# Transformer layer with paged forgetting and block attention, convolution and feed-forward

A Trainium2 kernel in raw Bass, and a series of changes to it. Each change is traced through the code, then its result is given.

The kernel streams weights through four `raw` buffers, which the scalar engine rounds into `w_h` and the vector engine completes with a remainder in `w_l`, so that the tensor engine can form products from high and low parts. The `ADA1` chunks give modulation rows that scale the inputs into `rows`, which are transposed into features and projected. Key and value tiles, forget-gate sums and prompt attention over `2 * HEADS` heads follow, with the `ADA2` chunks interleaved between heads, and later the paged units and the feed-forward part run. All products land in eight banks of the tensor `ps`. Five engine programs run side by side, and counted semaphores such as `raw_in`, `lo_made`, `w_used`, `ada_made` and `ps_ready` order every reuse of a buffer or bank.

## The inputs

The reference program's inputs, by name, type and shape:

~~~text
x_prompt: float32 [1, 256, 1024]
x_sample: float32 [8, 8, 1024]
cache_fox_k: float32 [1, 80, 128, 6, 64]
cache_fox_v: float32 [1, 80, 128, 6, 64]
cache_fox_logf: float32 [1, 80, 128, 6]
cache_moba_k: float32 [1, 80, 128, 6, 64]
cache_moba_v: float32 [1, 80, 128, 6, 64]
state_conv: float32 [1, 8, 2, 256]
state_ffn: float32 [1, 8, 2, 5632]
page_table: int32 [8, 8]
c_prompt: float32 [1, 1024]
c_sample: float32 [8, 1024]
w_ada: float32 [1, 1024, 6144]
b_ada: float32 [1, 6144]
w_in: float32 [1, 1024, 3078]
b_f: float32 [1, 6]
conv_w: float32 [1, 3, 256]
w_o: float32 [1, 1024, 1024]
ln1_g: float32 [1, 1024]
ln1_b: float32 [1, 1024]
w_up: float32 [1, 1024, 5632]
ffn_conv_w: float32 [1, 3, 5632]
ffn_conv_b: float32 [1, 5632]
w_down: float32 [1, 2816, 1024]
ln2_g: float32 [1, 1024]
ln2_b: float32 [1, 1024]
~~~

## The kernel

This version passes the check below. Parts that the changes do not touch are left out, as marked.

~~~python
from contextlib import ExitStack
import numpy as np
import concourse.bass as bass
from concourse import mybir
F32 = mybir.dt.float32
F32R = mybir.dt.float32r
I32 = mybir.dt.int32
ALU = mybir.AluOpType
ACT = mybir.ActivationFunctionType
AX = mybir.AxisListType
P = 128
D = 1024
KD = D // P
TP, SEQS, TS = 256, 8, 8
TSA = SEQS * TS
TOK = TP + TSA
HEADS, HD = 6, 64
AW = HEADS * HD
PAIRS = HEADS // 2
CW = D // 4
PAST, PAGE = 1024, 128
PAGES = PAST // PAGE
POOL = 80
DFF = 2816
FT = DFF // P
MBLK, NBLK = 256, PAST // 256
NEG = -1.0e30
SCALE = HD ** -0.5
ALPHA = 2.0 ** 0.25
EPS = 1e-5
BP = SEQS // 2
ROWS = 112
CH = 256
BLK = D // CH
N_ADA1, N_ADA2 = 2 * BLK, 4 * BLK
N_IN, N_O, N_UP, N_DOWN = 12, KD // 2, FT, FT // 2
CHB = KD * CH * 4
AT_IN = N_ADA1
AT_ADA2 = AT_IN + N_IN
AT_O = AT_ADA2 + N_ADA2
AT_UP = AT_O + N_O
AT_DOWN = AT_UP + N_UP
CB, CC, CX, FQ, FK, FV, MQ, MK, MV = 0, 2, 4, 6, 9, 12, 15, 18, 21
N_PROJ = 24
MIXED = [0, 1, 6, 7, 8, 15, 16, 17]
C_IDENT, C_SELTOK = 0, 128
C_EARLY = C_SELTOK + 2 * P
C_TRI, C_ONES, C_DIAG, C_ALIBI = (C_EARLY + P * i for i in range(4))
C_SELB = C_ALIBI + 256
C_PAGEM = C_SELB + 128
C_FOXNEW = C_PAGEM + PAGES
C_MOBANEW = C_FOXNEW + BP * TSA
C_MOBAPAST = C_MOBANEW + BP * TSA
C_SCAN = C_MOBAPAST + PAST
C_RANK = C_SCAN + TOK
C_ALL = C_RANK + NBLK
def slopes():
    return 2.0 ** (-8.0 * np.arange(1, HEADS + 1) / HEADS)
# ... lines 59 to 96 left out
    def __init__(self, eng, sem):
        self.eng, self.sem, self.start, self.turn, self.per, self.k = eng, sem, 0, 0, 0, 0
    def link(self, instruction):
        self.k += 1
        instruction.then_inc(self.sem, 1)
        self.eng.wait_ge(self.sem, self.turn * self.per + (self.start + self.k))
    def enter(self, turn, per):
        self.turn, self.per, self.k = turn, per, 0
    def close(self, turns):
        assert self.k == self.per
        self.start, self.turn, self.per, self.k = self.start + turns * self.per, 0, 0, 0
class Chunk:
    def __init__(self, base, turn, k):
        self.j = turn * 4 + k
        self.n = turn * 4 + (base + k)
        self.raw, self.slot = (base + k) % 4, (base + k) % 2
        self.loads = turn + ((base + k) // 4 + 1)
        self.base, self.turn, self.k = base, turn, k
    def before(self):
        return Chunk(self.base, self.turn, self.k - 1) if self.k else Chunk(self.base, self.turn - 1, 3)
def ring(eng, base, count, step, done=0):
    turns = count // 4
    def turn(i, frm=0):
        for k in range(frm, 4):
            step(Chunk(base, i, k))
# ... lines 122 to 127 left out
class Ada:
    def __init__(self, a):
        self.a = a
        self.late = a >= N_ADA1
        j = a - N_ADA1 if self.late else a
        self.chunk = Chunk(AT_ADA2 if self.late else 0, j // 4, j % 4)
        self.part, self.block = (a // BLK, a % BLK) if self.late else (a % 2, a // 2)
        self.column = self.part * D + self.block * CH
        self.bank, self.spread_bank, self.back = (5, 6, 1) if self.late else (a % 2, 2 + a % 2, 2)
ADA1 = [Ada(a) for a in range(N_ADA1)]
ADA2 = [Ada(a) for a in range(N_ADA1, N_ADA1 + N_ADA2)]
ADA_HEADS = 2 * HEADS - 1
WITH_HEAD = [range(min(N_ADA2 * n // ADA_HEADS, N_ADA2), min(N_ADA2 * (n + 1) // ADA_HEADS, N_ADA2))
             for n in range(2 * HEADS)]
def after(eng, semaphore, count):
    if not isinstance(count, int) or count > 0:
        eng.wait_ge(semaphore, count)
EVACS = "AAAAAAVVAVAV" + "VAV"
BEFORE = {"A": 8, "V": 4}
PER = {e: EVACS.count(e) for e in "AV"}
def evacs(stage, position, engine):
    return stage * PER[engine] + (BEFORE[engine] + EVACS[:position + 1].count(engine))
def build(nc, a, o):
    ctx = ExitStack()
    with ctx:
        sem = lambda n: ctx.enter_context(nc.semaphore(n))
        place = [1152]
        def region(size):
            at = place[0]
            place[0] += -(-size // 32) * 32
            return at
        def sb(name, shape, dt=F32, at=None):
            if at is None:
                at = region(int(np.prod(shape[1:])) * 4)
            return nc.alloc_sbuf_tensor_at(name, shape, dt, offset=at)
# ... lines 163 to 174 left out
        B = region(4 * CH * 4)
# ... lines 176 to 184 left out
        H = region(2 * KD * TOK * 4)
# ... lines 186 to 195 left out
        T = region(12096)
# ... lines 197 to 206 left out
        R = region(8 * CHB)
# ... lines 208 to 213 left out
        XS = N_PROJ * TOK * 4
        X = region(56320)
# ... lines 216 to 228 left out
        M = X + 56320 - 16384
        region(32768)
        mods = sb("mods", [P, 6, 2, D], at=M)
        ff_last = sb("ff_last", [P, 44, 32], at=M + 16384)
        ln_gb2 = sb("ln2_g_b", [P, 2, D], at=M + 16384 + 5632)
        SH_A, SC_A, GT_A, SH_F, SC_F, GT_F = range(6)
        ps = ctx.enter_context(nc.psum_tensor("ps", [P, 8, 512], F32))
        psf = ps[:, :, :].rearrange("p b c -> p (b c)")
        ident = const[:, C_IDENT:C_IDENT + P]
        token_tiles = [(kv, kind, tt) for kv in (k_tok, v_tok) for kind in range(2) for tt in range(3)]
        NT = [P, P, TSA]
        PR = [0, 0, 1]
        const_in, tables_in, x_in, c_in, small_in = (
            sem(n) for n in ("const_in", "tables_in", "x_in", "c_in", "small_in"))
        bias_in = [sem(f"bias_in{i}") for i in range(4)]
        bias_zeroed, state_zeroed, state_in, lf_in = sem("bias_zeroed"), sem("state_zeroed"), sem("state_in"), sem("lf_in")
        raw_in = [sem(f"raw_in{i}") for i in range(4)]
        hi_made, lo_made, w_used = sem("hi_made"), sem("lo_made"), sem("w_used")
        silu_made, ct_ready, ct_copied, ch_hi, ch_lo = (
# ... lines 248 to 287 left out
        def raw_k(c):
            return raw[c.raw][:, :].rearrange("p (k c) -> p k c", k=KD)
        def hi_lo(c):
            return (w[c.slot][:, :].rearrange("p (k c) -> p k c", k=KD) for w in (w_h, w_l))
        def load_logf(eng, n):
            page = eng.value_load(pages[0:1, n:n + 1], min_val=0, max_val=POOL - 1)
            eng.dma_start(lf_rows[n:n + 1, :], a["cache_fox_logf"][0, bass.ds(page, 1)]
                          .rearrange("o s h -> o (s h)")).then_inc(lf_in, 16)
        block = ctx.enter_context(nc.Block())
        @block.sync
        def _(sp):
# ... lines 299 to 302 left out
            def slot_free(c):
                after(sp, lo_made, c.n - 3)
            def load_ada(d):
                c = d.chunk
                slot_free(c)
                for k in (0, 4):
                    sp.dma_start(raw_k(c)[:, k:k + 4, :],
                                 w_ada[:, k:k + 4, d.column:d.column + CH]).then_inc(raw_in[c.raw], 16)
                after(sp, ada_made, d.a - 3)
                sp.dma_start(b_ada[d.a % 4][0:9, :], a["b_ada"][:, d.column:d.column + CH].to_broadcast([9, CH]))\
                    .then_inc(bias_in[d.a % 4], 16)
            for d in ADA1[:2]:
                load_ada(d)
            sp.dma_start(xt[:, 0:2, :], a["x_prompt"].rearrange("g (t p) d -> p (g t) d", p=P)).then_inc(x_in, 16)
            sp.dma_start(xt[0:TSA, 2, :], a["x_sample"].rearrange("b t d -> (b t) d")).then_inc(x_in, 16)
            for d in ADA1[2:]:
                load_ada(d)
            def other_loads():
                sp.dma_start(const[:, C_EARLY:C_ALL], a["const"][:, C_EARLY:C_ALL]).then_inc(tables_in, 16)
                sp.wait_ge(state_zeroed, 1)
                for g in range(4):
                    for at, n, src in ((0, 16, a["state_ffn"].rearrange("l b r (t g j) -> g (l b r) t j", g=4, j=32)),
                                       (16, 3, a["ffn_conv_w"].rearrange("l w (t g j) -> g (l w) t j", g=4, j=32)),
                                       (19, 1, a["ffn_conv_b"].rearrange("l (t g j) -> g l t j", g=4, j=32))):
                        sp.dma_start(state_raw[32 * g + at:32 * g + at + n, 0:44, :], src[g]).then_inc(state_in, 16)
                    for at, n, src in ((0, 16, a["state_conv"].rearrange("l b r (t g j) -> g (l b r) t j", g=4, j=32)),
                                       (16, 3, a["conv_w"].rearrange("l w (t g j) -> g (l w) t j", g=4, j=32))):
                        sp.dma_start(state_raw[32 * g + at:32 * g + at + n, 44:46, :], src[g]).then_inc(state_in, 16)
            some = SEQS * PAGES // 2 // (N_IN - 4)
            for j in range(N_IN):
# ... lines 333 to 337 left out
                if j == 0:
                    sp.dma_start(b_f[:, :], a["b_f"].rearrange("l h -> h l")).then_inc(small_in, 16)
                    sp.dma_start(pages[:, :], a["page_table"].rearrange("b (o p) -> o (b p)", o=1))\
                        .then_inc(small_in, 16)
# ... lines 342 to 348 left out
            def page_numbers(bp):
                return [[sp.value_load(pages[0:1, bass.ds(bp * (2 * PAGES) + (par * PAGES + page), 1)],
                                       min_val=0, max_val=POOL - 1) for page in range(PAGES)] for par in range(2)]
            def page_of(cache, number):
                return cache[0, bass.ds(number, 1)].rearrange("o s h d -> (o s) (h d)")
# ... lines 354 to 369 left out
            def store_new():
                sp.wait_ge(toka_moved, 6)
                sp.wait_ge(tokv_moved, 6)
                for src, kind, po, so in ((v_tok, 0, "fv_p", "fv_s"), (v_tok, 1, "mv_p", "mv_s"),
                                             (k_tok, 0, "fk_p", "fk_s"), (k_tok, 1, "mk_p", "mk_s")):
                    sp.dma_start(o[po].rearrange("l g (t p) h d -> p (l g t) (h d)", p=P),
                                  src[:, kind, 0:2, :]).then_inc(kv_stored, 16)
                    sp.dma_start(o[so].rearrange("l b t h d -> (l b t) (h d)"), src[0:TSA, kind, 2, :])\
                        .then_inc(kv_stored, 16)
                sp.wait_ge(logft_moved, 1)
                for tt in range(2):
                    sp.dma_start(o["lf_p"][0, 0, tt * P:tt * P + P, :], lf_out[:, tt, :]).then_inc(stored, 16)
                sp.dma_start(o["lf_s"].rearrange("l b t h -> (l b t) h"), lf_out[0:TSA, 2, :]).then_inc(stored, 16)
            def store_conv():
                sp.wait_ge(convlast_made, 1)
                for g in range(4):
                    for at, n, dst in ((0, 16, o["conv_s"]), (16, 2, o["conv_p"])):
                        sp.dma_start(dst.rearrange("l b r (t g j) -> g (l b r) t j", g=4, j=32)[g],
                                      conv_last_t[32 * g + at:32 * g + at + n, :, :]).then_inc(stored, 16)
# ... lines 389 to 396 left out
            numbers = page_numbers(0)
            sp.wait_ge(ht_ready, BLK)
            sp.wait_ge(kv_stored, 16 * 8)
            load_v(0, 0, numbers)
            sp.wait_ge(w_used, AT_O)
            load_k(0, 0, numbers)
            sp.wait_ge(ada_made, N_ADA1 + N_ADA2)
            sp.dma_start(ln_g[:, :], a["ln1_g"].to_broadcast([P, D])).then_inc(g_b_in, 16)
            sp.dma_start(ln_b[:, :], a["ln1_b"].to_broadcast([P, D])).then_inc(g_b_in, 16)
# ... lines 406 to 429 left out
            def load_up(c):
                slot_free(c)
                for m in range(2):
                    sp.dma_start(raw_k(c)[:, :, m * P:m * P + P],
                                 w_up[:, :, bass.ds(c.j * P + m * DFF, P)]).then_inc(raw_in[c.raw], 16)
            ring(sp, AT_UP, N_UP, load_up)
            sp.wait_ge(hl_made, BLK + 6)
            sp.dma_start(ln_gb2[:, 0, :], a["ln2_g"].to_broadcast([P, D])).then_inc(ln_in, 16)
            sp.dma_start(ln_gb2[:, 1, :], a["ln2_b"].to_broadcast([P, D])).then_inc(ln_in, 16)
# ... lines 439 to 454 left out
        def _(pe):
            mm = pe.matmul
            def product(out, lhs, rhs, start, stop):
                mm(out, lhs[0], rhs[0], start=start, stop=False)
                mm(out, lhs[0], rhs[1], start=False, stop=False)
                return mm(out, lhs[1], rhs[0], start=False, stop=stop)
# ... lines 461 to 466 left out
            def ada(d):
                c = d.chunk
                pe.wait_ge(lo_made, c.n + 1)
                after(pe, ada_made, d.a + 1 - d.back)
                for half, w in enumerate(hi_lo(c)):
                    for k in range(KD):
                        t = mm(ps[0:18, d.bank, 0:CH], ch[:, k, :], w[:, k, :],
                               start=half == 0 and k == 0, stop=half == 1 and k == KD - 1)
                t.then_inc(w_used, 1)
            def spread(d):
                pe.wait_ge(ada_made, d.a + 1)
                after(pe, mods_made, d.a + 1 - d.back)
                for m in range(2):
                    at = C_SELTOK + m * P
                    t = mm(ps[:, d.spread_bank, m * CH:m * CH + CH], const[0:18, at:at + P], ada_row[d.a % 2][:, :],
                           start=True, stop=True)
                t.then_inc(ex_ready, 1)
            def block_to_features(b):
                pe.wait_ge(rows_made, b + 1)
                after(pe, hl_made, b - 1)
                for kk in range(2):
                    k = 2 * b + kk
                    for tt in range(3):
                        t = pe.transpose(ps[:, 4 + k % 4, tt * P:tt * P + NT[tt]],
                                         rows[0:NT[tt], tt, k * P:k * P + P], ident[0:NT[tt], 0:NT[tt]])
                t.then_inc(ht_ready, 1)
            for d in ADA1:
                ada(d)
                if d.a:
                    spread(ADA1[d.a - 1])
                if d.a % 2 and d.a >= 5:
                    block_to_features((d.a - 5) // 2)
            spread(ADA1[-1])
            block_to_features(BLK - 2)
            block_to_features(BLK - 1)
            def to_features():
                for tt in range(3):
                    if tt:
                        pe.wait_ge(rows_made, BLK + tt)
                    else:
                        pe.wait_ge(row0_made, 1)
                    for half in range(2):
                        for k in range(4):
                            kk = 4 * half + k
                            t = pe.transpose(ps[:, 2 * tt + half, k * P:k * P + NT[tt]],
                                             ln_rows[0:NT[tt], tt, kk * P:kk * P + P], ident[0:NT[tt], 0:NT[tt]])
                        t.then_inc(ht_ready, 1)
            h = (h_h, h_l)
            def product_tiles(c, bank, count_before):
                hi, lo = hi_lo(c)
                for m in range(2):
# ... lines 518 to 521 left out
                    t.then_inc(w_used if m else tile_ready, 1)
            pe.wait_ge(hl_made, BLK)
            def in_step(c):
                pe.wait_ge(lo_made, c.n + 1)
                product_tiles(c, 2 * c.raw, 0)
            ring(pe, AT_IN, N_IN, in_step)
            pe.wait_ge(tile_moved, N_PROJ - 2)
            pe.wait_ge(lf_in, 16 * SEQS * PAGES)
            for hh in range(HEADS):
                t = pe.transpose(ps[:, 1, 64 * hh:64 * hh + 64], lf_rows[:, hh:PAGE * HEADS:HEADS], ident[0:64, 0:64])
            t.then_inc(lft_ready, 1)
            def tokens(n):
                at, tt = (FK, MK, FV, MV)[n // 3], n % 3
                after(pe, (toka_moved, tokv_moved)[n % 2], (n - 2) // 2)
                for p in range(PAIRS):
                    t = pe.transpose(ps[0:NT[tt], 4 + n % 4, p * P:p * P + P],
                                     proj[:, at + p, tt * P:tt * P + NT[tt]], ident)
                t.then_inc(tok_ready, 1)
            pe.wait_ge(tile_moved, N_PROJ)
            for n in range(4):
                tokens(n)
            pe.wait_ge(wff_lo, 1)
            for k in range(KD):
                t = product(ps[0:HEADS, 0, 0:TOK], [wff_h[:, k, :], wff_l[:, k, :]], [x[:, k, :] for x in h],
                            k == 0, k == KD - 1)
            t.then_inc(ff_ready, 1)
            for n in range(4, 12):
                tokens(n)
            pe.wait_ge(tables_in, 16)
            pe.wait_ge(lfsum_made, 1)
            for bp in range(BP):
                out = ps[:, 3, bp * P:bp * P + P]
                flat = [lf_sum[:, n, 2 * bp:2 * bp + 2, :].rearrange("p b c -> p (b c)") for n in range(2)]
                mm(out, flat[0], const[:, C_TRI:C_TRI + P], start=True, stop=False)
                t = mm(out, flat[1], const[:, C_ONES:C_ONES + P], start=False, stop=True)
            t.then_inc(suffix_ready, 1)
            pe.wait_ge(logf_made, 1)
            for tt in range(3):
                t = pe.transpose(ps[0:NT[tt], 2, 8 * tt:8 * tt + HEADS], forget[:, 1, tt * P:tt * P + NT[tt]],
                                 ident[0:HEADS, 0:HEADS])
            t.then_inc(logft_ready, 1)
            pe.wait_ge(cum_made, 1)
            pe.wait_ge(toka_moved, 6)
            pe.wait_ge(tokv_moved, 6)
            def prompt_scores(n):
                kind, hh = n // HEADS, n % HEADS
                q, k = ((FQ, FK), (MQ, MK))[kind]
                r = slice(HD * (hh % 2), HD * (hh % 2) + HD)
                for qt, at in ((0, 0), (1, P)):
                    keys = P * (qt + 1)
                    out = ps[:, n % 2, at:at + keys]
                    t = mm(out, proj[r, q + hh // 2, qt * P:qt * P + P], proj[r, k + hh // 2, 0:keys],
                           start=True, stop=kind == 1)
                    if kind == 0:
                        t = mm(out, const[0:HEADS, C_IDENT + hh:C_IDENT + hh + 1].to_broadcast([HEADS, P]),
                               ncum[:, 0:keys], start=False, stop=True)
                t.then_inc(ps_ready, 1)
            def with_ada(chunks):
                for i in chunks:
                    ada(ADA2[i])
                    if i:
                        spread(ADA2[i - 1])
            prompt_scores(0)
            prompt_scores(1)
            for n in range(2 * HEADS):
                kind, hh = n // HEADS, n % HEADS
                with_ada(WITH_HEAD[n][:1])
                if n == 0:
                    pe.wait_ge(suffix_made, 1)
                    pe.wait_ge(logft_moved, 1)
                pe.wait_ge(pnorm_made, n + 1)
                after(pe, ppt_moved, n - 1)
                base = 384 * (n % 2)
                for b, at in enumerate((0, P, 2 * P)):
                    t = pe.transpose(ps[:, 2 + n % 2, b * P:b * P + P], probs[:, base + at:base + at + P], ident)
                t.then_inc(ppt_ready, 1)
                if n + 2 < 2 * HEADS:
                    prompt_scores(n + 2)
                with_ada(WITH_HEAD[n][1:])
                pe.wait_ge(ppt_moved, n + 1)
                if hh % 2 == 0:
                    after(pe, py_moved, n // 2 - 1)
                bank, r = 4 + 3 * ((n // 2) % 2), HD * (hh % 2)
                pt = probs_t[:, 3 * (n % 2):3 * (n % 2) + 3, :]
                mm(ps[r:r + HD, bank, 0:TP], v_tok[:, kind, 0, HD * hh:HD * hh + HD],
                   pt[:, 0:2, :].rearrange("p a b -> p (a b)"), start=True, stop=True)
                t = mm(ps[r:r + HD, bank, P:TP], v_tok[:, kind, 1, HD * hh:HD * hh + HD], pt[:, 2, :],
                       start=False, stop=True, skip_group_check=True)
                if hh % 2:
# ... lines 611 to 618 left out
            def first_free(position):
                if position >= 3:
                    e = EVACS[position - 3]
                    pe.wait_ge(moved_a if e == "A" else moved_v, EVACS[:position - 2].count(e))
# ... lines 623 to 702 left out
            pe.wait_ge(py_moved, HEADS)
            pe.wait_ge(mods_made, N_ADA1 + N_ADA2)
            transpose_k(None, 0)
            def units(bp, first, last):
# ... lines 707 to 745 left out
            to_features()
            pe.wait_ge(hl_made, BLK + 6)
            def up_step(c):
                pe.wait_ge(lo_made, c.n + 1)
                product_tiles(c, 2 * c.raw, N_PROJ)
            ring(pe, AT_UP, N_UP, up_step)
            pe.wait_ge(tile_moved, N_PROJ + 2 * N_UP)
            x = (act_h, act_l)
            project_step(Chunk(AT_DOWN, 0, 0), x, 0, True, False)
# ... lines 755 to 763 left out
        def _(act):
            cp = ACT.Copy
            do = act.activation
            link = Chain(act, act_link).link
            def round_hi(c, n):
                act.wait_ge(raw_in[c.raw], c.loads * 32)
                after(act, w_used, c.n - 1)
                do(w_h[c.slot][:, 0:n], raw[c.raw][:, 0:n], cp).then_inc(hi_made, 1)
# ... lines 772 to 776 left out
            def ada_mods(d):
                act.wait_ge(ex_ready, d.a + 1)
                do(mods[:, d.part, :, d.block * CH:d.block * CH + CH],
                   ps[:, d.spread_bank, :].rearrange("p (a c) -> p a c", a=2), cp,
                   bias=0.0 if d.part in (SH_A, SH_F) else 1.0).then_inc(mods_made, 1)
            def block_hi(b):
                act.wait_ge(ht_ready, b + 1)
                do(h_h[:, 2 * b:2 * b + 2, :], ps[:, 4 + 2 * b % 4:6 + 2 * b % 4, 0:TOK], cp).then_inc(hh_made, 1)
            for d in ADA1:
                round_hi(d.chunk, KD * CH)
                if d.a >= 3:
                    ada_mods(ADA1[d.a - 3])
                if d.a == 7:
                    block_hi(0)
            ada_mods(ADA1[-3])
            ada_mods(ADA1[-2])
            block_hi(1)
            ada_mods(ADA1[-1])
            block_hi(BLK - 2)
            round_hi(Chunk(AT_IN, 0, 0), KD * CH)
            block_hi(BLK - 1)
            def features_hi():
                for tt in range(3):
                    for half in range(2):
                        act.wait_ge(ht_ready, BLK + 2 * tt + half + 1)
                        do(h_h[:, 4 * half:4 * half + 4, tt * P:tt * P + NT[tt]],
                           ps[:, 2 * tt + half, :].rearrange("p (k t) -> p k t", k=4)[:, :, 0:NT[tt]],
                           cp).then_inc(hh_made, 1)
            act.wait_ge(small_in, 48)
            do(wff_h[:, :, :], wff[:, :, :], cp).then_inc(wff_hi, 1)
            def move_tiles(c, bank):
                for m in range(2):
                    act.wait_ge(w_used if m else tile_ready, c.n + 1 if m else c.j + 1)
                    do(proj[:, bass.ds(c.j * 2 + m, 1), :].rearrange("p o t -> p (o t)"),
                       ps[:, bank + m, 0:TOK], cp).then_inc(tile_moved, 1)
            some = SEQS * PAGES // 2 // (N_IN - 4)
            for j in range(1, N_IN):
# ... lines 814 to 817 left out
                move_tiles(c.before(), 2 * c.before().raw)
            last = Chunk(AT_IN, N_IN // 4 - 1, 3)
            move_tiles(last, 2 * last.raw)
            round_hi(ADA2[0].chunk, KD * CH)
            def take_tokens(n):
                act.wait_ge(tok_ready, n + 1)
                dst, kind, tt = token_tiles[n]
                do(dst[0:NT[tt], kind, tt, :], ps[0:NT[tt], 4 + n % 4, 0:AW], cp).then_inc(toka_moved, 1)
            take_tokens(0)
            take_tokens(2)
            take_tokens(4)
            act.wait_ge(absz_made, 1)
            do(forget[:, 2, :], forget[:, 1, :], ACT.Exp, scale=-1.0).then_inc(act_step, 1)
            act.wait_ge(act_step, 1)
            do(forget[:, 3, :], forget[:, 2, :], ACT.Ln, bias=1.0).then_inc(softplus_made, 1)
            for n in range(6, 12, 2):
                take_tokens(n)
            def prompt_exp(n):
                act.wait_ge(pnb_made, n + 1)
                after(act, ppt_ready, n - 1)
                for qt, at, w in ((0, 0, P), (1, P, TP)):
                    t = do(probs[:, 384 * (n % 2) + at:384 * (n % 2) + at + w], ps[:, n % 2, at:at + w], ACT.Exp,
                           bias=p_nb[:, n, qt:qt + 1], scale=SCALE, accum_out=p_sum[:, n, qt:qt + 1])
                t.then_inc(pexp_made, 1)
            def next_hi(chunks):
                for i in chunks:
                    if i + 1 < N_ADA2:
                        round_hi(ADA2[i + 1].chunk, KD * CH)
            prompt_exp(0)
# ... lines 847 to 875 left out
            def unit_exp(kind, u):
                act.wait_ge(stats_made, u + 1)
                do(probs[:, :], probs[:, :] if kind else psf[:, 0:PAST + TSA], ACT.Exp, bias=u_nb[:, 0:1], scale=SCALE,
                   accum_out=u_sum[:, 0:1]).then_inc(exp_made, 1)
            def unit(kind, u, last):
# ... lines 881 to 893 left out
                act.wait_ge(inv_made, u + 1)
                do(y_row[:, :], ps[:, 6, 0:AW], cp, scale=u_inv[:, 0:1]).then_inc(yrow_made, 1)
            unit(0, 0, False)
            unit(1, 1, False)
# ... lines 898 to 907 left out
            def move_out(n):
                act.wait_ge(w_used, (AT_UP, AT_DOWN + N_DOWN)[n])
                for m in range(0, KD, 2):
                    do(y_t[:, m, :], ps[:, m, 0:TOK], cp).then_inc(outa_moved, 1)
# ... lines 912 to 929 left out
            def conv_in(c):
# ... lines 931 to 933 left out
                for m in range(2):
# ... lines 935 to 937 left out
                    do(e[:, m, 258:338].rearrange("p (b t) -> p b t", b=SEQS)[:, :, 2:10],
                       ps[:, bank, TP:TOK].rearrange("p (b t) -> p b t", b=SEQS), cp).then_inc(tile_moved, 1)
            def first_tap(c):
                e, acc = ext[c.slot], acc2[c.slot]
                act.wait_ge(past_in, c.j + 1)
                act.wait_ge(tile_moved, c.j * 2 + (N_PROJ + 2))
                act.wait_ge(ext_moved, c.j * 2 + 2)
                after(act, actf_made, c.j - 1)
# ... lines 946 to 949 left out
            def silu_gate(c):
                act.wait_ge(conv_made, c.j + 1)
                acc = acc2[c.slot]
                do(acc[:, 0, :], acc[:, 0, :], ACT.Silu).then_inc(gate_made, 1)
            def act_hi(c):
                act.wait_ge(actf_made, c.j + 1)
                do(act_h[:, bass.ds(c.j, 1), :].rearrange("p o t -> p (o t)"), act_f[:, :], cp).then_inc(acth_made, 1)
# ... lines 957 to 964 left out
            def up_step(c):
                round_hi(c, KD * CH)
                ffn_act(c.before().before())
# ... lines 968 to 979 left out
        def _(dve):
# ... lines 981 to 983 left out
            def make_lo(c, n):
                dve.wait_ge(hi_made, c.n + 1)
                after(dve, w_used, c.n - 1)
                dve.tensor_sub(w_l[c.slot][:, 0:n], raw[c.raw][:, 0:n], w_h[c.slot][:, 0:n].bitcast(F32))\
                    .then_inc(lo_made, 1)
# ... lines 989 to 994 left out
            def ada_rows(d):
                dve.wait_ge(w_used, d.chunk.n + 1)
                dve.wait_ge(bias_in[d.a % 4], 16 * (d.a // 4 + 1))
                after(dve, ex_ready, d.a - 1)
                dve.tensor_add(ada_row[d.a % 2][:, :], ps[0:18, d.bank, 0:CH], b_ada[d.a % 4][:, :])\
                    .then_inc(ada_made, 1)
            def block_lo(b):
                dve.wait_ge(hh_made, b + 1)
                dve.tensor_sub(h_l[:, 2 * b:2 * b + 2, :], ps[:, 4 + 2 * b % 4:6 + 2 * b % 4, 0:TOK],
                               h_h[:, 2 * b:2 * b + 2, :].bitcast(F32)).then_inc(hl_made, 1)
            for d in ADA1:
                make_lo(d.chunk, KD * CH)
                if d.a:
                    ada_rows(ADA1[d.a - 1])
                if d.a == 7:
                    block_lo(0)
            ada_rows(ADA1[-1])
            block_lo(1)
            at = slice(D - CH, D)
            dve.wait_ge(mods_made, N_ADA1)
            for tt in range(3):
                t = dve.tensor_mul(rows[0:NT[tt], tt, at], xt[0:NT[tt], tt, at], mods[0:NT[tt], SC_A, PR[tt], at])
            link(t)
            dve.wait_ge(rows_made, BLK - 1)
            for tt in range(3):
                t = dve.tensor_add(rows[0:NT[tt], tt, at], rows[0:NT[tt], tt, at], mods[0:NT[tt], SH_A, PR[tt], at])
            t.then_inc(rows_made, 1)
            block_lo(BLK - 2)
            make_lo(Chunk(AT_IN, 0, 0), KD * CH)
            block_lo(BLK - 1)
            def features_lo():
                for tt in range(3):
                    for half in range(2):
                        dve.wait_ge(hh_made, BLK + 2 * tt + half + 1)
                        s = (slice(None), slice(4 * half, 4 * half + 4), slice(tt * P, tt * P + NT[tt]))
                        dve.tensor_sub(h_l[s], ps[:, 2 * tt + half, :].rearrange("p (k t) -> p k t", k=4)
                                       [:, :, 0:NT[tt]], h_h[s].bitcast(F32)).then_inc(hl_made, 1)
            dve.wait_ge(wff_hi, 1)
            dve.tensor_sub(wff_l[:, :, :], wff[:, :, :], wff_h[:, :, :].bitcast(F32)).then_inc(wff_lo, 1)
            u_s = u_ext[:, :, 258:338].rearrange("p c (b t) -> p c b t", b=SEQS)
            def short_conv(c):
                dve.tensor_copy(u_s[:, c, :, 0:2], st_t[:, 44 + c, 0:16].rearrange("p (b r) -> p b r", r=2))
                dve.tensor_mul(u_s[:, c, :, 2:10], proj[:, CC + c, TP:TOK].rearrange("p (b t) -> p b t", b=SEQS),
                               proj[:, CX + c, TP:TOK].rearrange("p (b t) -> p b t", b=SEQS))
                link(dve.tensor_mul(u_ext[:, c, 2:258], proj[:, CC + c, 0:TP], proj[:, CX + c, 0:TP]))
                link(dve.tensor_scalar(u_acc[:, c, :], u_ext[:, c, 0:336], st_t[:, 44 + c, 16:17], None, ALU.mult))
                for j in (1, 2):
                    link(stt(u_acc[:, c, :], u_ext[:, c, j:j + 336], st_t[:, 44 + c, 16 + j:17 + j], u_acc[:, c, :],
                             ALU.mult, ALU.add))
                dve.tensor_mul(proj[:, CB + c, 0:TP], proj[:, CB + c, 0:TP], u_acc[:, c, 0:TP])
                new = proj[:, CB + c, TP:TOK].rearrange("p (b t) -> p b t", b=SEQS)
                got = u_acc[:, c, 256:336].rearrange("p (b t) -> p b t", b=SEQS)[:, :, 2:10]
                dve.tensor_mul(new, new, got)
                dve.tensor_copy(conv_last[:, c, 0:16].rearrange("p (b r) -> p b r", r=2), u_s[:, c, :, 8:10])
                link(dve.tensor_copy(conv_last[:, c, 16:18], u_ext[:, c, 256:258]))
            for j in range(1, N_IN):
# ... lines 1051 to 1053 left out
                    dve.transpose(st_t[:, :, :], state_raw[:, :, :]).then_inc(dve_misc, 1)
                    dve.wait_ge(dve_misc, 1)
                    link(dve.memset(u_ext[:, :, 0:2], 0.0))
                if j == N_IN - 4:
                    dve.wait_ge(tile_moved, CX + 2)
                    short_conv(0)
                if j == N_IN - 3:
                    short_conv(1)
                    dve.transpose(conv_last_t[:, :, :], conv_last[:, :, :]).then_inc(convlast_made, 1)
            def take_tokens(n):
                dve.wait_ge(tok_ready, n + 1)
                dst, kind, tt = token_tiles[n]
                dve.tensor_copy(dst[0:NT[tt], kind, tt, :], ps[0:NT[tt], 4 + n % 4, 0:AW]).then_inc(tokv_moved, 1)
            take_tokens(1)
            take_tokens(3)
            make_lo(ADA2[0].chunk, KD * CH)
            dve.wait_ge(tables_in, 16)
            dve.wait_ge(lfsum_zeroed, 1)
            dve.wait_ge(lft_ready, 1)
            lf = [lf_sum[:, n, :, 0:PAGES * HEADS].rearrange("p b (g h) -> p b g h", h=HEADS) for n in range(2)]
            for hh in range(HEADS):
                t = dve.tensor_copy(lf[0][:, :, :, hh],
                                    ps[:, 1, 64 * hh:64 * hh + 64].rearrange("p (b g) -> p b g", g=PAGES))
            link(t)
            dve.wait_ge(ff_ready, 1)
            link(dve.tensor_scalar(forget[:, 0, :], ps[0:HEADS, 0, 0:TOK], b_f[:, 0:1], None, ALU.add))
            stt(forget[:, 1, :], forget[:, 0, :], -1.0, forget[:, 0, :], ALU.mult, ALU.max).then_inc(absz_made, 1)
            for g in range(PAGES - 2, -1, -1):
                t = dve.tensor_add(lf[1][:, :, g, :], lf[1][:, :, g + 1, :], lf[0][:, :, g + 1, :])
                if g:
                    link(t)
            t.then_inc(lfsum_made, 1)
            take_tokens(5)
            take_tokens(7)
            dve.wait_ge(softplus_made, 1)
            stt(forget[:, 1, :], forget[:, 0, :], 0.0, forget[:, 3, :], ALU.min, ALU.subtract).then_inc(logf_made, 1)
            dve.wait_ge(logf_made, 1)
            link(dve.tensor_tensor_scan(forget[:, 2, :], const[0:HEADS, C_SCAN:C_SCAN + TOK], forget[:, 1, :], 0.0,
                                        ALU.mult, ALU.add))
            dve.tensor_scalar(ncum[:, :], forget[:, 2, :], -1.0 / SCALE, None, ALU.mult).then_inc(cum_made, 1)
            for n in (9, 11):
                take_tokens(n)
            dve.wait_ge(suffix_ready, 1)
            dve.tensor_copy(c_suffix[:, :, :], ps[:, 3, :].rearrange("p (b s) -> p b s", b=BP))\
                .then_inc(suffix_made, 1)
            dve.wait_ge(logft_ready, 1)
            for tt in range(3):
                t = dve.tensor_copy(lf_out[0:NT[tt], tt, :], ps[0:NT[tt], 2, 8 * tt:8 * tt + HEADS])
            t.then_inc(logft_moved, 1)
            dve.wait_ge(cum_made, 1)
            dve.wait_ge(newbias_zeroed, 1)
            for par in range(2):
                t = dve.tensor_copy(bias_r[64 * par:64 * par + HEADS, PAST:PAST + TSA], ncum[:, TP:TOK])
                t.then_inc(newbias_made, 1)
            def prompt_stats(n):
                kind, hh = n // HEADS, n % HEADS
                dve.wait_ge(ps_ready, n + 1)
                s = ps[:, n % 2, :]
                if kind == 0:
# ... lines 1113 to 1120 left out
                link(dve.tensor_reduce(p_max[:, n, 1:2], s[:, P:3 * P], AX.X, ALU.max))
                dve.tensor_scalar(p_nb[:, n, :], p_max[:, n, :], -SCALE, None, ALU.mult).then_inc(pnb_made, 1)
            prompt_stats(0)
            for n in range(2 * HEADS):
# ... lines 1125 to 1130 left out
                dve.tensor_scalar(probs[:, base + P:base + 384], probs[:, base + P:base + 384], p_inv[:, n, 1:2], None,
                                  ALU.mult).then_inc(pnorm_made, 1)
                for i in WITH_HEAD[n]:
                    if i + 1 < N_ADA2:
# ... lines 1135 to 1150 left out
            def unit_stats(bp, kind, u):
# ... lines 1152 to 1155 left out
                if kind == 0:
                    link(dve.tensor_add(new, new, mask))
                    link(dve.tensor_reduce(u_max[:, 0:1], psf[:, 0:PAST + TSA], AX.X, ALU.max))
                    dve.tensor_scalar(u_nb[:, 0:1], u_max[:, 0:1], -SCALE, None, ALU.mult).then_inc(stats_made, 1)
                    return
                link(dve.tensor_reduce(gates[:, 0:NBLK], psf[:, 0:PAST].rearrange("p (b k) -> p b k", b=NBLK), AX.X,
# ... lines 1162 to 1173 left out
                link(dve.tensor_reduce(u_max[:, 0:1], probs[:, :], AX.X, ALU.max))
                dve.tensor_scalar(u_nb[:, 0:1], u_max[:, 0:1], -SCALE, None, ALU.mult).then_inc(stats_made, 1)
            def take_y(bp, kind):
                q = (FQ, MQ)[kind]
# ... lines 1178 to 1200 left out
            LINKS = 2 + 7
# ... lines 1202 to 1223 left out
            def move_out(n):
                dve.wait_ge(w_used, (AT_UP, AT_DOWN + N_DOWN)[n])
                for m in range(1, KD, 2):
                    dve.tensor_copy(y_t[:, m, :], ps[:, m, 0:TOK]).then_inc(outv_moved, 1)
            move_out(0)
            def residual(n, tt, gate):
                r = slice(0, NT[tt])
                dve.wait_ge(back_ready, 3 * n + tt + 1)
                row = ln_rows[r, tt, :]
                link(dve.tensor_mul(row, mods[r, gate, PR[tt], :], psf[r, 1024 * tt:1024 * tt + D]))
                stt(row, xt[r, tt, :], ALPHA, row, ALU.mult, ALU.add, accum_out=ln_s[r, tt, 0:1]).then_inc(res_made, 1)
            def inverse_std(n, tt):
                s = ln_s[0:NT[tt], tt, :]
                dve.wait_ge(std_made, 3 * n + tt + 1)
                link(dve.reciprocal(s[:, 4:5], s[:, 3:4]))
                dve.tensor_mul(s[:, 5:6], s[:, 1:2], s[:, 4:5]).then_inc(stat_made, 1)
            def ffn_rows(tt):
                r = slice(0, NT[tt])
                dve.wait_ge(normed, tt + 1)
                link(dve.tensor_mul(ln_rows[r, tt, :], xt[r, tt, :], mods[r, SC_F, PR[tt], :]))
                dve.tensor_add(ln_rows[r, tt, :], ln_rows[r, tt, :], mods[r, SH_F, PR[tt], :]).then_inc(rows_made, 1)
# ... lines 1245 to 1261 left out
            def past_rows(c):
                for m in range(2):
                    src = st_t[:, bass.ds(c.j + m * FT, 1), 0:16].rearrange("p o (b r) -> p (o b) r", r=2)
                    t = dve.tensor_copy(ext[c.slot][:, m, 258:338].rearrange("p (b t) -> p b t", b=SEQS)[:, :, 0:2],
                                        src)
                t.then_inc(past_in, 1)
# ... lines 1268 to 1287 left out
            def act_lo(c):
                dve.wait_ge(actf_made, c.j + 1)
                dve.wait_ge(acth_made, c.j + 1)
                dve.tensor_sub(act_l[:, bass.ds(c.j, 1), :].rearrange("p o t -> p (o t)"), act_f[:, :],
                               act_h[:, bass.ds(c.j, 1), :].rearrange("p o t -> p (o t)").bitcast(F32))\
                    .then_inc(actl_made, 1)
# ... lines 1294 to 1336 left out
        def _(pool):
# ... lines 1338 to 1356 left out
            pool.wait_ge(tables_in, 16)
            pool.wait_ge(rows_made, BLK)
            pool.memset(lf_sum[:, :, :, :], 0.0).then_inc(lfsum_zeroed, 1)
            pool.wait_ge(lft_ready, 1)
            pool.memset(bias_r[:, PAST:PAST + TSA], 0.0).then_inc(newbias_zeroed, 1)
            pool.wait_ge(cum_made, 1)
            pool.wait_ge(logft_ready, 1)
            for q in qblk:
# ... lines 1365 to 1376 left out
            def build_bias(bp):
                after(pool, s_ready, bp * 2 - 1)
                pool.tensor_tensor(bias_r[:, 0:PAST].rearrange("p (g s) -> p g s", g=PAGES),
                                   c_suffix[:, bass.ds(bp, 1), :].to_broadcast([P, PAGES, P]),
                                   const[:, C_PAGEM:C_PAGEM + PAGES].unsqueeze(2).to_broadcast([P, PAGES, P]),
                                   ALU.mult).then_inc(bias_built, 1)
            pool.wait_ge(tile_moved, N_PROJ)
            pool.wait_ge(suffix_made, 1)
            pool.wait_ge(newbias_made, 2)
            def units(bp):
# ... lines 1387 to 1392 left out
            pool.wait_ge(g_b_in, 32)
            pool.wait_ge(mods_made, N_ADA1 + N_ADA2)
            pool.wait_ge(q_built, 2)
            both = lambda row: row[:, :].unsqueeze(1).to_broadcast([P, 2, D])
# ... lines 1397 to 1420 left out
            for tt in range(3):
                if tt:
                    pool.wait_ge(rows_made, BLK + tt)
                scale_row(0, ln_gb1, tt)
            pool.memset(ff_last[:, :, :], 0.0).then_inc(fflast_zeroed, 1)
# ... lines 1426 to 1438 left out
NAMES = ["x_prompt", "x_sample", "cache_fox_k", "cache_fox_v", "cache_fox_logf", "cache_moba_k", "cache_moba_v",
# ... lines 1440 to 1448 left out
def kernel(**inputs):
# ... lines 1450 to 1454 left out
    a = {n: nc.dram_tensor(f"in_{n}", x.shape, mybir.dt.from_np(x.dtype), kind="ExternalInput").ap()
         for n, x in arrays.items()}
    o = {n: nc.dram_tensor(f"out_{n}", s, F32, kind="ExternalOutput").ap() for n, s in outputs()}
# ... lines 1458 to 1461 left out
~~~

## The check

Each version is built for the chip and then run in the instruction-level simulator with its race detector on. The run must end, and the outputs must be finite and agree with the reference within bounds. A version can fail by a data race (a PSUM bank conflict among them), a semaphore race, a deadlock, NaN or inf, wrong values, a read of memory that it has not written, or a refusal by the build. The simulator fills memory that was never written with NaN and refuses most reads of bytes that still belong to an earlier tile.

## Change 1, to the kernel above

~~~diff
--- before.py
+++ after.py
@@ -563,6 +563,8 @@
             pe.wait_ge(cum_made, 1)
             pe.wait_ge(toka_moved, 6)
             pe.wait_ge(tokv_moved, 6)
+            pe.wait_ge(suffix_made, 1)
+            pe.wait_ge(logft_moved, 1)
             def prompt_scores(n):
                 kind, hh = n // HEADS, n % HEADS
                 q, k = ((FQ, FK), (MQ, MK))[kind]
@@ -582,13 +584,11 @@
                     if i:
                         spread(ADA2[i - 1])
             prompt_scores(0)
-            prompt_scores(1)
             for n in range(2 * HEADS):
                 kind, hh = n // HEADS, n % HEADS
+                if n + 1 < 2 * HEADS:
+                    prompt_scores(n + 1)
                 with_ada(WITH_HEAD[n][:1])
-                if n == 0:
-                    pe.wait_ge(suffix_made, 1)
-                    pe.wait_ge(logft_moved, 1)
                 pe.wait_ge(pnorm_made, n + 1)
                 after(pe, ppt_moved, n - 1)
                 base = 384 * (n % 2)
~~~

The waits on `suffix_made` and `logft_moved` move ahead of the first `prompt_scores` call, and `prompt_scores(n + 1)` is added at the top of each head iteration in place of `prompt_scores(1)` before the loop. Two things are to be checked: whether `ps_ready` reaches `n + 1` exactly when head `n`'s scores are in `ps`, and whether each score bank is rewritten only after `prompt_exp` has read it.

Before the loop `prompt_scores(0)` posts `ps_ready` 1. Iteration 0 opens with the added call, `prompt_scores(1)`, which posts 2. The diff leaves the older call below the `probs` transposes, `if n + 2 < 2 * HEADS:`, so iteration 0 also runs `prompt_scores(2)` and posts 3. Iteration 1 opens with `prompt_scores(n + 1)`, which is head 2 a second time, and posts 4. The count that head 2 awaits is therefore reached while another write of its scores is still to come. The count 4 that head 3 awaits also stands for head 2, a fault met later.

Both writes of head 2 go to `ps[:, n % 2, at:at + keys]`, bank 0. `prompt_stats(2)` passes `dve.wait_ge(ps_ready, n + 1)` at 3 and reads `s = ps[:, n % 2, :]`, the same bank. `WITH_HEAD[0][1:]` is empty, so between the post of 3 and the second write the tensor engine meets only `pe.wait_ge(ppt_moved, n + 1)` at 1, which concerns head 0. The second write and the vector read of bank 0 are unordered.

Verdict: it fails with a data race.

Result: the version failed with a data race.

~~~text
PsumBankConflict: PSUM bank conflict (core 0): DVE READ(ps) and the earlier PE WRITE(ps) both use PSUM bank 0, partitions 0-31, and nothing orders them: the earlier instruction is PE instruction #863 and engine DVE is only synchronized with PE instructions through #860. Two engines may not access one 2048-byte PSUM bank within the same 32-partition quadrant at the same time, reads included and whether or not their bytes overlap (here partitions 0-127 on PE and 0-127 on DVE): the bank is one single-ported RAM per partition and the hardware does not arbitrate. On trn2 the NEFF runs to completion and NRT reports TRAINIUM_NC_ERROR_TYPE_PSUM_COLLISION (NRT_EXEC_COMPLETED_WITH_ERR, code 1004), a colliding read can return corrupted data and a colliding Activation or DVE write is mostly dropped; measured for every pairing of a PE write, an Activation read or write and a DVE read or write in one block, clean across quadrants and across banks. Order the two with a semaphore wait, or put them on different banks. (neuron-cc's scheduler fences such pairs, in a pass concourse does not run; Tile serializes the accesses to each PSUM bank.)
[cut]
~~~

## Change 2, to the kernel above

~~~diff
--- before.py
+++ after.py
@@ -235,7 +235,7 @@
         ps = ctx.enter_context(nc.psum_tensor("ps", [P, 8, 512], F32))
         psf = ps[:, :, :].rearrange("p b c -> p (b c)")
         ident = const[:, C_IDENT:C_IDENT + P]
-        token_tiles = [(kv, kind, tt) for kv in (k_tok, v_tok) for kind in range(2) for tt in range(3)]
+        token_tiles = [(kv, kind, tt) for kv in (v_tok, k_tok) for kind in range(2) for tt in range(3)]
         NT = [P, P, TSA]
         PR = [0, 0, 1]
         const_in, tables_in, x_in, c_in, small_in = (
@@ -530,23 +530,18 @@
             for hh in range(HEADS):
                 t = pe.transpose(ps[:, 1, 64 * hh:64 * hh + 64], lf_rows[:, hh:PAGE * HEADS:HEADS], ident[0:64, 0:64])
             t.then_inc(lft_ready, 1)
-            def tokens(n):
-                at, tt = (FK, MK, FV, MV)[n // 3], n % 3
+            pe.wait_ge(wff_lo, 1)
+            pe.wait_ge(tile_moved, N_PROJ)
+            for k in range(KD):
+                t = product(ps[0:HEADS, 0, 0:TOK], [wff_h[:, k, :], wff_l[:, k, :]], [x[:, k, :] for x in h],
+                            k == 0, k == KD - 1)
+            t.then_inc(ff_ready, 1)
+            for n, (at, tt) in enumerate((at, tt) for at in (FV, MV, FK, MK) for tt in range(3)):
                 after(pe, (toka_moved, tokv_moved)[n % 2], (n - 2) // 2)
                 for p in range(PAIRS):
                     t = pe.transpose(ps[0:NT[tt], 4 + n % 4, p * P:p * P + P],
                                      proj[:, at + p, tt * P:tt * P + NT[tt]], ident)
                 t.then_inc(tok_ready, 1)
-            pe.wait_ge(tile_moved, N_PROJ)
-            for n in range(4):
-                tokens(n)
-            pe.wait_ge(wff_lo, 1)
-            for k in range(KD):
-                t = product(ps[0:HEADS, 0, 0:TOK], [wff_h[:, k, :], wff_l[:, k, :]], [x[:, k, :] for x in h],
-                            k == 0, k == KD - 1)
-            t.then_inc(ff_ready, 1)
-            for n in range(4, 12):
-                tokens(n)
             pe.wait_ge(tables_in, 16)
             pe.wait_ge(lfsum_made, 1)
             for bp in range(BP):
@@ -563,6 +558,8 @@
             pe.wait_ge(cum_made, 1)
             pe.wait_ge(toka_moved, 6)
             pe.wait_ge(tokv_moved, 6)
+            pe.wait_ge(suffix_made, 1)
+            pe.wait_ge(logft_moved, 1)
             def prompt_scores(n):
                 kind, hh = n // HEADS, n % HEADS
                 q, k = ((FQ, FK), (MQ, MK))[kind]
@@ -586,9 +583,6 @@
             for n in range(2 * HEADS):
                 kind, hh = n // HEADS, n % HEADS
                 with_ada(WITH_HEAD[n][:1])
-                if n == 0:
-                    pe.wait_ge(suffix_made, 1)
-                    pe.wait_ge(logft_moved, 1)
                 pe.wait_ge(pnorm_made, n + 1)
                 after(pe, ppt_moved, n - 1)
                 base = 384 * (n % 2)
@@ -825,12 +819,11 @@
                 do(dst[0:NT[tt], kind, tt, :], ps[0:NT[tt], 4 + n % 4, 0:AW], cp).then_inc(toka_moved, 1)
             take_tokens(0)
             take_tokens(2)
-            take_tokens(4)
             act.wait_ge(absz_made, 1)
             do(forget[:, 2, :], forget[:, 1, :], ACT.Exp, scale=-1.0).then_inc(act_step, 1)
             act.wait_ge(act_step, 1)
             do(forget[:, 3, :], forget[:, 2, :], ACT.Ln, bias=1.0).then_inc(softplus_made, 1)
-            for n in range(6, 12, 2):
+            for n in range(4, 12, 2):
                 take_tokens(n)
             def prompt_exp(n):
                 act.wait_ge(pnb_made, n + 1)
@@ -1060,14 +1053,11 @@
                 if j == N_IN - 3:
                     short_conv(1)
                     dve.transpose(conv_last_t[:, :, :], conv_last[:, :, :]).then_inc(convlast_made, 1)
-            def take_tokens(n):
-                dve.wait_ge(tok_ready, n + 1)
-                dst, kind, tt = token_tiles[n]
-                dve.tensor_copy(dst[0:NT[tt], kind, tt, :], ps[0:NT[tt], 4 + n % 4, 0:AW]).then_inc(tokv_moved, 1)
-            take_tokens(1)
-            take_tokens(3)
             make_lo(ADA2[0].chunk, KD * CH)
             dve.wait_ge(tables_in, 16)
+            dve.wait_ge(ff_ready, 1)
+            link(dve.tensor_scalar(forget[:, 0, :], ps[0:HEADS, 0, 0:TOK], b_f[:, 0:1], None, ALU.add))
+            stt(forget[:, 1, :], forget[:, 0, :], -1.0, forget[:, 0, :], ALU.mult, ALU.max).then_inc(absz_made, 1)
             dve.wait_ge(lfsum_zeroed, 1)
             dve.wait_ge(lft_ready, 1)
             lf = [lf_sum[:, n, :, 0:PAGES * HEADS].rearrange("p b (g h) -> p b g h", h=HEADS) for n in range(2)]
@@ -1075,23 +1065,24 @@
                 t = dve.tensor_copy(lf[0][:, :, :, hh],
                                     ps[:, 1, 64 * hh:64 * hh + 64].rearrange("p (b g) -> p b g", g=PAGES))
             link(t)
-            dve.wait_ge(ff_ready, 1)
-            link(dve.tensor_scalar(forget[:, 0, :], ps[0:HEADS, 0, 0:TOK], b_f[:, 0:1], None, ALU.add))
-            stt(forget[:, 1, :], forget[:, 0, :], -1.0, forget[:, 0, :], ALU.mult, ALU.max).then_inc(absz_made, 1)
+            def take_tokens(n):
+                dve.wait_ge(tok_ready, n + 1)
+                dst, kind, tt = token_tiles[n]
+                dve.tensor_copy(dst[0:NT[tt], kind, tt, :], ps[0:NT[tt], 4 + n % 4, 0:AW]).then_inc(tokv_moved, 1)
+            take_tokens(1)
+            take_tokens(3)
             for g in range(PAGES - 2, -1, -1):
                 t = dve.tensor_add(lf[1][:, :, g, :], lf[1][:, :, g + 1, :], lf[0][:, :, g + 1, :])
                 if g:
                     link(t)
             t.then_inc(lfsum_made, 1)
-            take_tokens(5)
-            take_tokens(7)
             dve.wait_ge(softplus_made, 1)
             stt(forget[:, 1, :], forget[:, 0, :], 0.0, forget[:, 3, :], ALU.min, ALU.subtract).then_inc(logf_made, 1)
             dve.wait_ge(logf_made, 1)
             link(dve.tensor_tensor_scan(forget[:, 2, :], const[0:HEADS, C_SCAN:C_SCAN + TOK], forget[:, 1, :], 0.0,
                                         ALU.mult, ALU.add))
             dve.tensor_scalar(ncum[:, :], forget[:, 2, :], -1.0 / SCALE, None, ALU.mult).then_inc(cum_made, 1)
-            for n in (9, 11):
+            for n in range(5, 12, 2):
                 take_tokens(n)
             dve.wait_ge(suffix_ready, 1)
             dve.tensor_copy(c_suffix[:, :, :], ps[:, 3, :].rearrange("p (b s) -> p b s", b=BP))\
@@ -1100,7 +1091,6 @@
             for tt in range(3):
                 t = dve.tensor_copy(lf_out[0:NT[tt], tt, :], ps[0:NT[tt], 2, 8 * tt:8 * tt + HEADS])
             t.then_inc(logft_moved, 1)
-            dve.wait_ge(cum_made, 1)
             dve.wait_ge(newbias_zeroed, 1)
             for par in range(2):
                 t = dve.tensor_copy(bias_r[64 * par:64 * par + HEADS, PAST:PAST + TSA], ncum[:, TP:TOK])
~~~

The value tiles are transposed before the key tiles, the forget-gate product and its vector work move ahead of the token tiles, and the waits around `cum_made`, `suffix_made` and `logft_moved` are rearranged. Two things are to be checked: whether `ncum` is complete before it is copied into `bias_r`, and whether the waits on `tok_ready`, `toka_moved`, `tokv_moved` and `softplus_made` form no cycle.

The line that writes `ncum` is followed on the vector queue by `take_tokens` for tiles 5, 7, 9 and 11. Tile 5 is the third increment of `tokv_moved` and tile 7 the fourth. On the tensor engine, tile 11 waits for `tokv_moved` at `(n - 2) // 2`, which is 4. `take_tokens(11)` waits for `tok_ready` at 12, posted after that. The vector queue is strict FIFO (the Trainium skill, "TensorE: Matmul & The Clock Gate"), and tile 7 stands behind the `ncum` write, so the wait for 12 already covers that write before the copies into `bias_r`.

Tiles 0 to 3 are transposed without a wait, since their counts are at most 0. `ff_ready` comes before them, so `absz_made` needs no tile. The scalar engine takes 0 and 2 and then reaches `softplus_made`; the vector engine takes 1 and 3 before awaiting it. Tiles 4 to 7 need only counts 1 and 2, which those four supply. Tiles 8 to 11 need 3 and 4, from tiles 4 to 7. The waits run forward without a circle.

Verdict: it passes the check.

Result: the version passed the check.

## Change 3, to the kernel above

~~~diff
--- before.py
+++ after.py
@@ -1100,7 +1100,6 @@
             for tt in range(3):
                 t = dve.tensor_copy(lf_out[0:NT[tt], tt, :], ps[0:NT[tt], 2, 8 * tt:8 * tt + HEADS])
             t.then_inc(logft_moved, 1)
-            dve.wait_ge(cum_made, 1)
             dve.wait_ge(newbias_zeroed, 1)
             for par in range(2):
                 t = dve.tensor_copy(bias_r[64 * par:64 * par + HEADS, PAST:PAST + TSA], ncum[:, TP:TOK])
~~~

The vector engine's wait on `cum_made` before the copies of `ncum` into `bias_r` is removed. Two things are to be checked: whether the write of `ncum` is ordered before those copies by the waits that remain, and whether `newbias_zeroed` still orders the memset of `bias_r` before them.

The write of `ncum` carries `.then_inc(cum_made, 1)` and is not passed to `link`. Behind it the vector queue awaits `tok_ready` at 10 and 12, `suffix_ready`, `logft_ready` and `newbias_zeroed`. The tensor engine posts `tok_ready` 10 and 12 after `tokv_moved` 3 and 4, which are tiles 5 and 7, both taken before `ncum` is written. It posts `suffix_ready` after `lfsum_made` and `logft_ready` after `logf_made`, again both earlier vector work. None of these counts depends on the write.

The pool engine runs the memset of `bias_r[:, PAST:PAST + TSA]` with `.then_inc(newbias_zeroed, 1)`, so the memset is ordered before the copies. That memset stands above `pool.wait_ge(cum_made, 1)`, so this count does not cover `ncum` either.

The copies therefore read `ncum[:, TP:TOK]` with no semaphore behind its write. Six vector operations lie between, and the Trainium skill, "VectorE: DVE Perf Modes", records that one already removes a stale read, so it is the checker's ordering rule that is broken.

Verdict: it fails with a data race.

Result: the version failed with a data race.

~~~text
RaceCondition: Single-core race (core 0)
READ(minus_8_cum_80) without proper synchronization with prior op WRITE(minus_8_cum_80) which is DVE instruction #87, but this READ is only synchronized with DVE instructions through #86.
Prior Instruction I-7068 : DVE TensorScalarPtr wait:S[dve_step]>=21 out=[dt.float32@minus_8_cum_80_set:[[320, 6], [1, 320]]] in=[dt.float32@forget_98_set+640:[[1280, 6], [1, 320]], -8] op0=AluOpType.mult reverse0=False op1=AluOpType.bypass reverse1=False apply_transpose=False is_tensor_scalar_addr=False is_scalar_tensor_tensor=False is_tensor_tensor_scan=False negate_second_output=False  update:S[cum_made]++1
[cut]
~~~

## Change 4, to the kernel above

~~~diff
--- before.py
+++ after.py
@@ -825,12 +825,11 @@
                 do(dst[0:NT[tt], kind, tt, :], ps[0:NT[tt], 4 + n % 4, 0:AW], cp).then_inc(toka_moved, 1)
             take_tokens(0)
             take_tokens(2)
-            take_tokens(4)
             act.wait_ge(absz_made, 1)
             do(forget[:, 2, :], forget[:, 1, :], ACT.Exp, scale=-1.0).then_inc(act_step, 1)
             act.wait_ge(act_step, 1)
             do(forget[:, 3, :], forget[:, 2, :], ACT.Ln, bias=1.0).then_inc(softplus_made, 1)
-            for n in range(6, 12, 2):
+            for n in range(4, 12, 2):
                 take_tokens(n)
             def prompt_exp(n):
                 act.wait_ge(pnb_made, n + 1)
@@ -1006,10 +1005,9 @@
                 make_lo(d.chunk, KD * CH)
                 if d.a:
                     ada_rows(ADA1[d.a - 1])
-                if d.a == 7:
-                    block_lo(0)
+                if d.a % 2 and d.a >= 5:
+                    block_lo((d.a - 5) // 2)
             ada_rows(ADA1[-1])
-            block_lo(1)
             at = slice(D - CH, D)
             dve.wait_ge(mods_made, N_ADA1)
             for tt in range(3):
~~~

The scalar engine takes token tile 4 after the `Exp` and `Ln` steps, and the vector engine runs `block_lo(0)` and `block_lo(1)` inside the `ADA1` loop at chunks 5 and 7. Two things are to be checked: whether `hh_made` can reach the count each `block_lo` awaits without later vector work, and whether `softplus_made` can be reached without `toka_moved` counting tile 4.

`block_lo(0)` awaits `hh_made` 1, raised by `block_hi(0)` after `round_hi` of chunk 7 and `ada_mods` of chunk 4. Chunk 7's load needs `lo_made` 4 and its rounding `w_used` 6, which is `ada` through chunk 5 and so `lo_made` 6. `ada_mods` of chunk 4 needs `spread` of chunk 4, so `ada_made` 5. At chunk 5 the vector engine has run `make_lo` six times and `ada_rows` five times, so all are met. Block 0 of `rows` uses modulation chunks 0 and 1 only. `block_lo(1)` stands after eight `make_lo` and seven `ada_rows`; `block_hi(1)` follows `ada_mods` of chunk 6, which needs `ada_made` 7. `ada_rows` of chunk 7 feeds only later steps.

The scalar engine takes tiles 0 and 2 and then awaits `absz_made`. That needs `ff_ready`, which follows tiles 0 to 3, transposed with counts of at most 0. The vector engine takes tiles 5 and 7 before `softplus_made`; their transposes, and that of tile 6, need `toka_moved` at most 2. Tile 8 is the first to need 3, which is tile 4, taken after the `Ln` step.

Verdict: it passes the check.

Result: the version passed the check.

## Change 5, on top of change 2

~~~diff
--- before.py
+++ after.py
@@ -311,7 +311,7 @@
                 after(sp, ada_made, d.a - 3)
                 sp.dma_start(b_ada[d.a % 4][0:9, :], a["b_ada"][:, d.column:d.column + CH].to_broadcast([9, CH]))\
                     .then_inc(bias_in[d.a % 4], 16)
-            for d in ADA1[:2]:
+            for d in ADA1[:6]:
                 load_ada(d)
             sp.dma_start(xt[:, 0:2, :], a["x_prompt"].rearrange("g (t p) d -> p (g t) d", p=P)).then_inc(x_in, 16)
             sp.dma_start(xt[0:TSA, 2, :], a["x_sample"].rearrange("b t d -> (b t) d")).then_inc(x_in, 16)
~~~

The slice of `ADA1` loaded ahead of the two `xt` transfers grows from `ADA1[:2]` to `ADA1[:6]`. Two things are to be checked: whether `raw_in` at `c.loads * 32` in `round_hi` stands for the arrival of chunk `c` in its `raw` buffer, and whether `lo_made` and `ada_made` keep each load from overwriting `raw` or `b_ada` data still to be read.

The second loop is still `for d in ADA1[2:]:`, so chunks 2 to 5 are loaded twice. Each `load_ada` adds 32 to its `raw_in`. For `raw[2]` the sequence is chunk 2 at 32, chunk 2 again at 64, chunk 6 at 96. `round_hi` of chunk 6 awaits `c.loads * 32`, which is 64, and so can pass before chunk 6 lands. That is a fault, but it concerns a load issued after all the repeats.

The first repeat is chunk 2. By then the sync engine has awaited `lo_made` 2 and `ada_made` 2, for chunk 5. Its own waits are `c.n - 3` and `d.a - 3`, both -1, so `after` adds none. `ada_made` 2 is `ada_rows` of chunk 1, which stands behind `make_lo` of chunk 2, so `raw[2]` has been read. `b_ada[2]` is read by `ada_rows` of chunk 2, one iteration later, and nothing orders that read before the repeated transfer into `b_ada[d.a % 4][0:9, :]`. The repeat brings the same bias columns, so this overwrite alone would not change a value on a chip, but it is an unordered write.

Verdict: it fails with a data race.

Result: the version failed with a data race.

~~~text
RaceCondition: Single-core race (core 0)
WRITE(b_ada2_64) without proper synchronization with prior op READ(b_ada2_64) which is DVE instruction #9, but this WRITE is only synchronized with DVE instructions through #7. The current op is SDMA packets on HWDGE queue of SP (qSPDynamicHW) engines 0,1,2,3,4,5,6,7,8 (#25 on engine 0).
Prior Instruction I-6916 : DVE TensorTensor wait:S[ex_ready]>=1 out=[dt.float32@ada_rows0_60_set:[[256, 18], [1, 256]]] in=[dt.float32@ps_set:[[4096, 18], [1, 256]], dt.float32@b_ada2_64_set:[[256, 18], [1, 256]]] op=AluOpType.add  update:S[ada_made]++1
[cut]
~~~

## Change 6, on top of change 2

~~~diff
--- before.py
+++ after.py
@@ -579,9 +579,10 @@
                     if i:
                         spread(ADA2[i - 1])
             prompt_scores(0)
-            prompt_scores(1)
             for n in range(2 * HEADS):
                 kind, hh = n // HEADS, n % HEADS
+                if n + 1 < 2 * HEADS:
+                    prompt_scores(n + 1)
                 with_ada(WITH_HEAD[n][:1])
                 pe.wait_ge(pnorm_made, n + 1)
                 after(pe, ppt_moved, n - 1)
@@ -589,8 +590,6 @@
                 for b, at in enumerate((0, P, 2 * P)):
                     t = pe.transpose(ps[:, 2 + n % 2, b * P:b * P + P], probs[:, base + at:base + at + P], ident)
                 t.then_inc(ppt_ready, 1)
-                if n + 2 < 2 * HEADS:
-                    prompt_scores(n + 2)
                 with_ada(WITH_HEAD[n][1:])
                 pe.wait_ge(ppt_moved, n + 1)
                 if hh % 2 == 0:
~~~

Each head's `prompt_scores` call moves from two heads ahead, after the `probs` transposes, to one head ahead, at the top of the iteration. Two things are to be checked: whether bank `(n + 1) % 2` of `ps` has been fully read when `prompt_scores(n + 1)` writes it, and whether `with_ada` can finish in iteration `n` without other engines needing `ps_ready` for head `n + 1`.

Head `n + 1` writes `ps[:, (n + 1) % 2]`, which last held head `n - 1`. At the top of iteration `n` the tensor engine has passed `pe.wait_ge(pnorm_made, n + 1)` of iteration `n - 1`, a count of `n`. That increment comes from the vector multiply on the `probs` half of head `n - 1`, which `prompt_exp(n - 1)` filled from that bank after `prompt_stats(n - 1)` had raised `pnb_made`. Both readers of the bank are behind it. In the version it starts from, head `n + 2` was written after count `n + 1`, the same distance. Heads 0 and 1 meet empty banks behind `cum_made` and `suffix_made`.

`prompt_scores(n + 1)` posts `ps_ready` `n + 2` ahead of both `with_ada` calls of iteration `n`. Those calls wait on `lo_made`, `ada_made` and `mods_made`. The other engines start with `prompt_stats(0)` and `prompt_exp(0)` before their loops, one head ahead, so beside `WITH_HEAD[n]` they ask for head `n + 1`, already posted. One call before the loop and eleven inside give twelve posts for twelve heads.

Verdict: it passes the check.

Result: the version passed the check.
